# A change to a kernel

A Trainium2 kernel in raw Bass. Each change is traced through the code before it is run; then its result is given, and at the end why.

## The inputs

From the reference program:

~~~python
D_MODEL = 2048
BATCH = 1
SEQ = 256
DEPTH = 1
NSA_HEADS = 8
NSA_KV_HEADS = 2
NSA_GROUP = NSA_HEADS // NSA_KV_HEADS
HEAD_DIM = 128
NSA_DIM = NSA_HEADS * HEAD_DIM
NSA_KV_DIM = NSA_KV_HEADS * HEAD_DIM
CMP_BLOCK = 32
CMP_STRIDE = 16
SEL_BLOCK = 64
SEL_TOPK = 16
WINDOW = 512
WIN_Q_BLOCK = 128
SEL_Q_BLOCK = 64
ROPE_THETA = 10000.0
FORCE_SCORE = 1e9
DN_HEADS = 8
DN_HEAD_DIM = 128
DN_DIM = DN_HEADS * DN_HEAD_DIM
DN_CHUNK = 64
CONV_K = 4
D_FF = -(-(8 * D_MODEL) // (3 * 256)) * 256
NORM_EPS = 1e-6
NEG_INF = -1e30
IN_SPLITS = (NSA_DIM, 6 * NSA_KV_DIM, 3 * NSA_HEADS, 3 * DN_DIM, DN_DIM, DN_HEADS, DN_HEADS, 2 * D_MODEL)
N_IN = sum(IN_SPLITS)
D_MIX = D_MODEL
RWKV_HEAD = 64
RWKV_WIDTH = D_MIX // 2
RWKV_HEADS = RWKV_WIDTH // RWKV_HEAD
DECAY_LORA = 64
AAA_LORA = 64
GATE_LORA = 160
GN_EPS = 64e-5
QK_NOPE = 128
QK_ROPE = 64
V_HEAD = 128
MLA_WIDTH = D_MIX - RWKV_WIDTH
MLA_HEADS = MLA_WIDTH // V_HEAD
Q_LORA = 512
KV_LORA = 512
Q_BLOCK = 128
CONV_W = 3
def setup_inputs(seed=0):
    out = dict(first_inputs(seed))
    for name, value in second_inputs(seed + 1).items():
        if name != "x":
            out[name + "_2"] = value
    return out
def setup_inputs(seed=0):
    import zlib
    import numpy as np
    out = dict(_drawn_inputs(seed))
    spreads = {}
    factors = {'norm1_w': 3.36,
     'dn_norm_w': 6.308,
     'cmp_pe_k': 8.0,
     'cmp_pe_v': 8.0,
     'norm2_w': 3.164,
     'rwkv_w2_2': 30.72,
     'rwkv_k_k_2': 13.705,
     'rwkv_gn_w_2': 10.665,
     'rwkv_gn_b_2': 29.752,
     'mla_q_norm_g_2': 8.0,
     'mla_kv_norm_g_2': 5.349,
     'ffn_conv_b_2': 18.685,
     'rwkv_k_a_2': 2.95,
     'ffn_norm_g_2': 4.994}
    for name, (base, spread) in spreads.items():
        noise = np.random.default_rng([zlib.crc32(name.encode()), seed]).standard_normal(out[name].shape)
        drawn = base * np.exp(spread * noise) if base else spread * noise
        out[name] = jnp.asarray(drawn.astype(out[name].dtype))
    for name, factor in factors.items():
        out[name] = (out[name] * factor).astype(out[name].dtype)
    return out
~~~

## The kernel

This version passes the check below. Parts that the changes do not touch are left out, as marked.

~~~python
import itertools
from contextlib import ExitStack
import numpy as np
import concourse.bass as bass
from concourse import mybir
F32 = mybir.dt.float32
F32R = mybir.dt.float32r
I32 = mybir.dt.int32
ALU = mybir.AluOpType
ACT = mybir.ActivationFunctionType
AX = mybir.AxisListType
MUL, ADD, SUB, MAX = ALU.mult, ALU.add, ALU.subtract, ALU.max
SEQ = 256
DM = 2048
# ... lines 15 to 17 left out
AHEAD = 3
WHOLE = {"cmp_w1_k", "cmp_w1_v", "mla_w_uq_2", "mla_w_ukv_2"}
NEG = -1e30
EPS = 1e-6
Q0, KV0, NG0, DQ0, DZ0, DA0, DB0, MG0 = 0, 1024, 2560, 2584, 5656, 6680, 6688, 6696
# ... lines 23 to 28 stand in the diff
GATES = [("tr", ("PE", 0.9), ("ACT", 0.5)), ("act", ("ACT", 1.9), ("DVE", 1.2)), ("exp", ("ACT", 1.9)), ("sp", ("DVE", 0.7)),
         ("cs", ("PE", 0.45), ("ACT", 0.5), ("DVE", 0.2)), ("kdf", ("ACT", 0.3))]
DELTA = [("tanh", ("ACT", 2.8)), ("silu", ("DVE", 1.7)), ("sq", ("ACT", 1.1)), ("ss", ("PE", 1.75), ("ACT", 2.5)),
         ("rec0", ("DVE", 3.4)), ("rec1", ("DVE", 3.4)), ("nrm", ("DVE", 2.6)), ("gb", ("PE", 0.9), ("ACT", 1.9), ("DVE", 1.4)),
# ... lines 33 to 37 left out
RECUR = [("lw", ("PE", 1.75), ("DVE", 0.9), ("ACT", 2.4)), ("dec", ("DVE", 1.9), ("+POOL", 4.8), ("ACT", 0.4)),
         ("kk", ("PE", 0.45), ("DVE", 0.42), ("ACT", 1.7)), ("nrm", ("DVE", 3.1)), ("em", ("DVE", 1.2)), ("exp", ("ACT", 2.9)),
         ("rk", ("PE", 0.45), ("DVE", 0.42)), ("ar", ("DVE", 2.6)), ("rows", ("PE", 1.3), ("ACT", 1.1))] \
# ... lines 41 to 74 left out
def rep(ap, n):
    return ap.unsqueeze(1).to_broadcast([ap.shape[0], n, ap.shape[1]])
class Count:
    def __init__(self, sem, known):
        self.sem, self.known, self.n, self.at = sem, known, 0, {}
    def inc(self, *name):
        self.n += 1
        if name:
            assert name not in self.at, name
            self.at[name] = self.n
        return 1
    def after(self, *name):
        return 1 if self.known is None else self.known[name]
# ... lines 88 to 90 left out
    def last(self):
        return max(self.n, 1)
# ... lines 93 to 114 left out
        self.ends, self.starts, self.mark = {}, {}, {}
# ... lines 116 to 136 left out
def plan(banks):
# ... lines 138 to 140 left out
    def rows(kind, key, name, kt, cl, k0=0):
# ... lines 142 to 156 left out
    def dn(g):
# ... lines 158 to 223 left out
    last = list(range(RK0 + 256, RK0 + 288)) + [-1] * 32 + list(range(CQ0 + 1024, CQ0 + 1088))
# ... lines 225 to 258 left out
        before = self.freed.get(b)
# ... lines 260 to 349 left out
        start, last = behind(parts, i)
# ... lines 351 to 362 left out
def build(nc, known=None):
# ... lines 364 to 367 left out
    M = len(blocks)
    index = {}
# ... lines 370 to 379 left out
    with ctx:
# ... lines 381 to 394 left out
        def sem(name):
            return ctx.enter_context(nc.semaphore(name))
# ... lines 397 to 399 left out
        hx_ = sb("hx", 32 * SEQ)
# ... lines 401 to 404 left out
        rs_ = sb("rs", SEQ + 16)
# ... lines 406 to 414 left out
        ps = [ctx.enter_context(nc.psum_tensor(f"ps{i}", [128, 512], F32)) for i in range(8)]
        used, hi, lo = count("s_used"), count("s_hi"), count("s_lo")
        mpe, mact, mdve, mpool = count("s_main_pe"), count("s_main_act"), count("s_main_dve"), count("s_main_pool")
# ... lines 418 to 423 left out
        xpool = count("s_mix_pool")
        rpool = [count(f"s_rw{s}_pool") for s in range(STREAMS)]
        ract = [count(f"s_rw{s}_act") for s in range(STREAMS)]
# ... lines 427 to 433 stand in the diff
        d_pos = nc.dram_tensor("in_pos_dram", [128, SEQ], I32, kind="ExternalInput").ap()
        d_lora = nc.dram_tensor("in_lora_dram", [128, 3 * 1024], F32, kind="ExternalInput").ap()
        d_w = nc.dram_tensor("in_w_dram", [total], F32, kind="ExternalInput").ap()
        d_out = nc.dram_tensor("out_0_dram", [128, 16 * SEQ], F32, kind="ExternalOutput").ap()
        xT = shaped(xT_[:, :], 16, SEQ)
        hx, hxr = [shaped(a[:, :], 16, 2, SEQ) for a in (hx_, hr)]
        hhF, hlF, hh, hl = hx[:, :, 0, :], hx[:, :, 1, :], hxr[:, :, 0, :], hxr[:, :, 1, :]
# ... lines 441 to 443 left out
        flat = shaped(hx_[:, :], 32, SEQ)
        yT = shaped(yT_[:, :], 16, SEQ)
        def C(name, a=0, b=None):
            at, n = cols[name]
            return cst[:, at + a:at + (n if b is None else b)]
        ident, ones, bones = C("ident"), C("ones"), C("bones")
        rs, rcol = rs_[:, 0:SEQ], rs_[:, SEQ:SEQ + 2]
# ... lines 451 to 472 left out
        gate = ar.take(2, 24)
# ... lines 474 to 492 left out
        um = ar.take(2, SEQ)
# ... lines 494 to 503 left out
        sqs, acc = ar.take(2, 512), ar.take(512)
# ... lines 505 to 538 left out
        qn, qp, kn = flat[:, 0:8, :], flat[:, 8:12, :], flat[:, 16:24, :]
        vm = shaped(hx_[:, 24 * SEQ:32 * SEQ], 2, 1024)
        rpt = flat[:, 12:14, :]
        Sm = [hx_[:, 12 * SEQ:16 * SEQ], ckvT.rearrange("p a b -> p (a b)")]
        PTm = [shaped(cqT[:, 2 * j:2 * j + 2, :].rearrange("p a b -> p (a b)"), 4, 128) for j in range(2)]
        def P(m):
            return m
        def need(key, *more):
            return [("data", index[key])] + list(more)
        sides = {"gates": [(n, x, need(("dn", 0, 0, 0))) for n, *x in GATES]}
        ready_ = [("gates", len(GATES))]
        names = [n for n, *_ in DELTA]
        sides["cv"] = [(f"conv{j}", [("DVE", 3.0)], need(("dn", g, j, 1), *ready_) + ([("dn", (g - 1) * len(names) + names.index("blk"))] if g else []))
                       for g in range(4) for j in range(3)]
        sides["dn"] = [(n, x, [("cv", 3 * g + 3)] if n == "tanh" else need(("dn", g, 3, 1)) if n == "z" else [])
                       for g in range(4) for n, *x in DELTA]
        sides["nsa"] = [(f"rq{g}", ROPE, need(("q", 2 * g + 1), *ready_)) for g in range(4)] \
            + [("rkc", ROPE, need(("kc", 1))), ("Bkc", [("DVE", 2.9)], []), ("rks", ROPE, need(("ks", 1))), ("rkw", ROPE, need(("kw", 1)))]
        for x in ("kc", "vc"):
            if x == "vc":
                sides["nsa"].append(("Bvc", [("DVE", 2.9)], need((x, 1))))
            sides["nsa"] += [("h" + x, [("PE", 0.2), ("DVE", 1.1)], need(("cmp" + x,))), ("t" + x, [("ACT", 1.0), ("DVE", 0.2)], []),
                             ("c" + x, [("PE", 0.4), ("ACT", 0.4)], [])]
        nsa_names = [n for n, _, _ in sides["nsa"]]
        turns_ = {}
        for name, first, count_, branches in (("nsa", [("nsa", len(sides["nsa"]))], 12, 3),
                                              ("mla", [("mla", 7)], 4, 1)):
            for s in range(2):
                sides[f"{name}{s}"] = []
            for t in range(count_):
                side, n = sides[f"{name}{t % 2}"], t // branches
# ... lines 570 to 615 left out
        last = {}
        before = {}
# ... lines 618 to 620 left out
        for m, (name, _, kt, cl) in enumerate(blocks):
# ... lines 622 to 627 left out
            starts, ends = p.starts.get(m, []), p.ends.get(m, [])
# ... lines 629 to 635 left out
        for m in range(M + 3):
            ends = p.ends.get(m - 1, [])
# ... lines 638 to 645 left out
            work["POOL"].append((m, 0.0, [("used", m - 1)] if 0 < m <= M else [], []))
            x = m + AHEAD
            split_too = x < M and x in order
# ... lines 649 to 654 left out
        places = arrange(work, sides)
# ... lines 656 to 660 left out
        def inv_mask(lev):
            return rep(C("MC", 64 * (lev - 3), 64 * (lev - 2)), 4)
        def small_blocks(Y):
            a = Y.rearrange("p m n -> p (m n)")
# ... lines 665 to 671 stand in the diff
                return "norm2"
            if u.kind == "down" and u.key[1] == 2:
                return ("attn_g", "final_g")[u.key[0] - 1]
# ... lines 675 to 677 left out
        def place_of(u):
            key = u.key
            if u.kind == "gate":
# ... lines 681 to 685 left out
            if u.kind == "up":
                return um[:, key[1] % 2, :]
            if u.kind == "gates":
                return qT[:, 7, :]
            if u.kind == "dn":
# ... lines 691 to 704 left out
        rs_read = {"norm2": index[("mg", 1, 15)], "attn_g": index[("fup", 1, 43)], "ffn_g": index[("rw", 7, 2)],
# ... lines 706 to 712 left out
        def _(e):
            def mm(out, l, r, start, stop):
                return e.matmul(out, l, r, start=start, stop=stop)
            def tr(out, i):
                return e.transpose(out, i, ident)
            def sums(tag):
                e.wait_ge(mpool.sem, mpool.after("acc", tag, 14))
                e.wait_ge(mact.sem, mact.after("sq", tag, 15))
                last = sqs[:, 1, :]
                if tag == "norm1":
                    for n in range(4):
                        a = (acc, last)[n // 2][:, SEQ * (n % 2):SEQ * (n % 2) + SEQ]
                        i = mm(ps[7][:, 0:SEQ], ones, a, n == 0, n == 3)
                else:
                    for c in (0, SEQ)[:2 if tag == "attn_g" else 1]:
                        mm(ps[7][:, c:c + SEQ], ones, acc[:, c:c + SEQ], True, False)
                        i = mm(ps[7][:, c:c + SEQ], ones, last[:, c:c + SEQ], False, True)
                i.then_inc(mpe.sem, mpe.inc("sum", tag))
# ... lines 731 to 772 left out
            def main():
                e.wait_ge(s_c0, 16)
                last = {}
                for u in units:
# ... lines 777 to 779 left out
                    for n, (m, k0, kt, off) in enumerate(u.parts):
# ... lines 781 to 794 left out
                        first, ends = n == 0, n == len(u.parts) - 1
# ... lines 796 to 811 left out
                        else:
                            for k in range(kt):
# ... lines 814 to 816 left out
                                w = slice(at + k * nc_, at + k * nc_ + 128)
                                start, stop = first and k == 0, ends and k == kt - 1
# ... lines 819 to 826 left out
                                for j in (k, k - 1) if k % 2 else ():
                                    w = slice(at + j * nc_, at + j * nc_ + 128)
                                    t = mm(out[:, 0:SEQ], ringl[:, w], moving(u, k0 + j)[0], False, stop and j == k - 1)
                        if off + 128 >= nc_ or u.kind in ("vs", "vw", "uv"):
# ... lines 831 to 837 stand in the diff
                e.wait_ge(mpool.sem, mpool.after("sc", index[("gates",)]))
                for i in range(2):
                    tr(ps[4][:, 128 * i:128 * i + 128], qT[:, 7, 128 * i:128 * i + 128])
                    t = mm(ps[4][:, 256 + i:257 + i], rs[:, 128 * i:128 * i + 128], ident[:, 0:1], True, True)
# ... lines 842 to 846 left out
                mm(ps[3][:, 16:32], ones, g16, True, True).then_inc(gpe.sem, gpe.inc("sums"))
                yield "cs"
# ... lines 849 to 878 left out
            def deltanet():
                take = turns(Rota([5, 6, 7]))
                for g in range(4):
# ... lines 882 to 887 left out
                    for s in range(2):
                        b = take(dact, "rs", s, g)
                        e.wait_ge(dact.sem, dact.after("sq", g))
# ... lines 891 to 895 left out
                    mm(shaped(ps[b][:, :], 4, 128), ones, UG, True, True).then_inc(dpe.sem, dpe.inc("gb", g))
# ... lines 897 to 960 left out
                    e.wait_ge(dpool.sem, dpool.after("sq", g))
# ... lines 962 to 1039 left out
            def rwkv(s):
# ... lines 1041 to 1045 left out
                X, XT, Y = w["X"], w["XT"], w["Y"]
                E, F, yc = w["E"], w["rk"], w["X"].rearrange("p a b -> p (a b)")[:, 0:256]
                sq = w["X"].rearrange("p a b -> p (a b)")[:, 256:512]
# ... lines 1049 to 1053 left out
                        e.wait_ge(ldve.sem, ldve.after("lora"))
# ... lines 1055 to 1077 left out
                    t.then_inc(pc.sem, pc.inc("rows", q))
# ... lines 1079 to 1128 left out
                    e.wait_ge(ac.sem, ac.after("sq", q))
# ... lines 1130 to 1138 left out
                    e.wait_ge(adve.sem, adve.after("sq", c))
# ... lines 1140 to 1191 left out
        def _(e):
            def copy(out, i, scale=1.0):
                return e.activation(out, i, ACT.Copy, scale=scale)
            def taken_in(tag, t):
                if tag == "final_g":
                    copy(flat[:, t, :], xT[:, t, :], scale=C(tag, t, t + 1)).then_inc(mact.sem, mact.inc("hh", tag, t))
                else:
                    copy(hh[:, t, :], xT[:, t, :], scale=C(tag, t, t + 1)).then_inc(mact.sem, mact.inc("hh", tag, t))
                if t >= 2:
                    e.wait_ge(mpool.sem, mpool.after("acc", tag, max(1, t - 2)))
                if tag == "attn_g":
                    e.activation(sqs[:, t % 2, SEQ:2 * SEQ], xT[:, t, :], ACT.Square, scale=C("normf", t, t + 1))\
                        .then_inc(mact.sem, mact.inc())
                e.activation(sqs[:, t % 2, 0:SEQ], xT[:, t, :], ACT.Square).then_inc(mact.sem, mact.inc("sq", tag, t))
            def root(tag, before=None):
                e.wait_ge(mpe.sem, mpe.after("sum", tag))
                if before is not None:
                    e.wait_ge(mpool.sem, mpool.after("sc", before))
                e.activation(rtmp if tag == "attn_g" else rs, ps[7][:, 0:SEQ], ACT.Sqrt, scale=1.0 / DM, bias=C("eps"))\
                    .then_inc(mact.sem, mact.inc("rt", tag))
            def parts_of_y(block_, i, h, gates_):
                for c, name in gates_:
                    e.wait_ge(c.sem, c.after(*name))
                for k in range(0, 8, 2):
                    copy(h[:, k:k + 2, :], yT[:, 8 * i + k:8 * i + k + 2, :])\
                        .then_inc(mact.sem, mact.inc("yh", block_, i, k))
            def evac0(u):
# ... lines 1219 to 1225 left out
                if u.kind in ("vs", "vw"):
                    e.wait_ge(gact.sem, gact.after("rcol"))
                    for i in range(2):
                        c = copy((vs if u.kind == "vs" else vw)[:, i, :], ps[u.bank][:, SEQ * i:SEQ * i + SEQ], scale=rcol[:, i:i + 1])
                        c.then_inc(mact.sem, mact.inc("free", u.i) if i else mact.inc())
                    return
                if u.kind == "uv":
                    a = key[0]
                    copy(vm[:, :, 256 * a:256 * a + 256], shaped(ps[u.bank][:, :], 2, SEQ)).then_inc(mact.sem, mact.inc("free", u.i))
                    return
                if u.kind in ("cmpkc", "cmpvc"):
                    if u.kind == "cmpvc":
                        e.wait_ge(npe.sem, npe.after("x", "kc"))
                    copy(hidT[0:33, :], ps[u.bank][0:33, 0:128]).then_inc(mact.sem, mact.inc("free", u.i))
                    return
                if u.kind == "gate":
# ... lines 1242 to 1244 left out
                    elif f == 2:
                        e.wait_ge(mpool.sem, mpool.after("gp"))
# ... lines 1247 to 1267 left out
                elif u.kind == "lora":
                    e.wait_ge(mpool.sem, mpool.after("pads"))
                elif u.kind == "rw":
                    q, j = key
                    if q >= 2 * STREAMS:
                        e.wait_ge(rpe[q % STREAMS].sem, rpe[q % STREAMS].after("rows", q - 2 * STREAMS))
                    else:
                        e.wait_ge(mpool.sem, mpool.after("pads2"))
                elif u.kind == "lat" and key[0] in (0, 4):
                    e.wait_ge(ldve.sem, ldve.after("pos" if key[0] == 0 else "cos"))
                copy(place_of(u), src).then_inc(mact.sem, mact.inc("free" if one_half(u) else "half", u.i))
            def evac1(u):
# ... lines 1280 to 1285 left out
                elif u.kind == "mg":
                    t = key[0] * 16 + key[1]
                    e.wait_ge(mpool.sem, mpool.after("sc", u.i))
                    e.activation(sg[t % 4], sg[t % 4], ACT.Tanh, scale=0.5).then_inc(mact.sem, mact.inc("sig", t))
                elif u.kind == "up" and key[0] == 1:
                    e.wait_ge(mdve.sem, mdve.after("m", key[1]))
                    copy(mixh[:, key[1], :], mixT[:, key[1], :]).then_inc(mact.sem, mact.inc("mixh", key[1]))
            def evac2(u):
                if u.kind == "gate" and u.key[0] == 2:
                    tanh_of(u)
                elif u.kind == "fup":
# ... lines 1297 to 1299 left out
                    copy(ah[:, at, :], alF[:, at, :]).then_inc(mact.sem, mact.inc("ah", f, t))
            def tanh_of(u):
                f, t = u.key
                c, name = (mpool, ("sc", u.i)) if f == 1 else (mdve, ("conv", t))
# ... lines 1304 to 1306 left out
                e.activation(tb[:, t % 4, :], cb[:, t % 4, :], ACT.Tanh, scale=0.5)\
                    .then_inc(mact.sem, mact.inc("tanh", u.i))
            def split(m):
                if m >= M or m not in order:
                    return
                k = order[m]
                n = blocks[m][2] * len(blocks[m][3])
                o, g = (m % RING) * BLK, (k % HIGH) * BLK
                e.wait_ge(s_ring[m % RING], 16 * (m // RING + 1))
                if k >= HIGH:
                    e.wait_ge(used.sem, used.after(split_[k - HIGH]))
                copy(high[:, g:g + n], ring[:, o:o + n]).then_inc(hi.sem, hi.inc(m))
# ... lines 1319 to 1330 stand in the diff
                    e.activation(sqs[:, j % 2, :], xT_[:, 512 * j:512 * j + 512], ACT.Square)\
                        .then_inc(mact.sem, mact.inc("sq", "norm1", 2 * j + 1))
                squares(0)
                squares(1)
                for m in range(M + 3):
                    yield m - 0.5
                    for u in p.ends.get(m - 1, []):
                        if u.i in SUMS:
                            root(SUMS[u.i], rs_read.get(SUMS[u.i]))
                        evac0(u)
                    for u in p.ends.get(m - 2, []):
                        if SUMS.get(u.i) == "attn_g":
                            e.wait_ge(mdve.sem, mdve.after("m2"))
                            e.activation(rs, rs, ACT.Sqrt, scale=1.0 / DM, bias=C("eps")).then_inc(mact.sem, mact.inc("rt2"))
                        evac1(u)
                    for u in p.ends.get(m - 3, []):
# ... lines 1347 to 1352 stand in the diff
                    if m == mark["up0"]:
                        parts_of_y(1, 0, yh[0], [(nact, ("o", 3))])
                    if m == mark["up1"]:
                        parts_of_y(1, 1, yh[1], [(ddve, ("y", 3))])
                    if m == mark["out1"]:
# ... lines 1358 to 1364 stand in the diff
                copy(gl, shaped(ps[4][:, 0:256], 2, 128)[:, :, 0:40]).then_inc(gact.sem, gact.inc("gl"))
                copy(rcol, ps[4][:, 256:258]).then_inc(gact.sem, gact.inc("rcol"))
                yield "tr"
                e.wait_ge(gact.sem, gact.after("gl"))
                e.activation(gate, gl[:, :, 0:24], ACT.Tanh, scale=0.5).then_inc(gact.sem, gact.inc("gate"))
                e.activation(beta, gl[:, :, 32:40], ACT.Tanh, scale=0.5).then_inc(gact.sem, gact.inc("beta"))
# ... lines 1371 to 1375 left out
                e.activation(sp2, sp2, ACT.Ln, bias=C("ones", 0, 1)).then_inc(gact.sem, gact.inc("ln"))
                yield "exp"
                gc16 = gct.rearrange("p a b -> p (a b)")
                e.wait_ge(gpe.sem, gpe.after("sums"))
                copy(gc16, ps[3][:, 0:16]).then_inc(gact.sem, gact.inc("gct"))
                copy(ngc.rearrange("p a b -> p (a b)"), ps[3][:, 0:16], scale=-1.0).then_inc(gact.sem, gact.inc("ngc"))
                yield "cs"
# ... lines 1383 to 1385 left out
            def deltanet():
# ... lines 1387 to 1390 left out
                for g in range(4):
# ... lines 1392 to 1395 left out
                    e.activation(tm, cv, ACT.Tanh, scale=0.5).then_inc(dact.sem, dact.inc("tanh", g))
                    yield "tanh"
                    e.wait_ge(ddve.sem, ddve.after("silu", g))
                    e.activation(tm[:, 0:4, :], cv[:, 0:4, :], ACT.Square, scale=0.5).then_inc(dact.sem, dact.inc("sq", g))
                    yield "sq"
                    for s in range(2):
                        b, _ = rota.take()
                        e.wait_ge(dpe.sem, dpe.after("ss", s, g))
                        e.activation(tm[:, 2 * s:2 * s + 2, :], shaped(ps[b][:, :], 2, SEQ), ACT.Sqrt,
                                     scale=(128.0, 1.0)[s], bias=C(("eps128", "eps")[s]))\
                            .then_inc(dact.sem, dact.inc("rs", s, g))
# ... lines 1407 to 1446 left out
                    e.wait_ge(mpool.sem, mpool.after("sc", index[("dn", g, 3, 1)]))
                    e.activation(tm[:, 4:6, :], zr[g % 2], ACT.Tanh, scale=0.5).then_inc(dact.sem, dact.inc("z", g))
# ... lines 1449 to 1458 left out
            def nsa_first():
                def compress(key, is_k):
# ... lines 1461 to 1465 left out
                    if is_k:
                        copy(kc, ps[3][:, 0:32], scale=0.5).then_inc(nact.sem, nact.inc("c", key))
# ... lines 1468 to 1495 left out
            def lora():
# ... lines 1497 to 1507 left out
            def rwkv(s):
# ... lines 1509 to 1513 left out
                yc, sq = [w["X"].rearrange("p a b -> p (a b)")[:, a:a + 256] for a in (0, 256)]
                rs = w["XT"].rearrange("p a b -> p (a b)")[:, 0:256]
# ... lines 1516 to 1542 left out
                    e.wait_ge(pc.sem, pc.after("rows", q))
# ... lines 1544 to 1573 left out
                    e.activation(sq, yc, ACT.Square).then_inc(ac.sem, ac.inc("sq", q))
# ... lines 1575 to 1578 left out
                        .then_inc(ac.sem, ac.inc("rs", q))
# ... lines 1580 to 1584 left out
                        .then_inc(aact.sem, aact.inc("rs", c))
# ... lines 1586 to 1612 left out
        def _(e):
            def tt(out, a, b, op):
                return e.tensor_tensor(out, a, b, op)
# ... lines 1616 to 1621 left out
            def low_of(tag, t):
                e.wait_ge(mact.sem, mact.after("hh", tag, t))
                stt(hl[:, t, :], xT[:, t, :], C(tag, t, t + 1), hh[:, t, :], MUL, SUB).then_inc(mdve.sem, mdve.inc("hl", tag, t))
            def inverse_root(tag):
                r = rtmp if tag == "attn_g" else rs
                e.wait_ge(mact.sem, mact.after("rt", tag))
                e.reciprocal(r, r).then_inc(mdve.sem, mdve.inc() if tag == "attn_g" else mdve.inc("rs", tag))
                if tag == "attn_g":
                    e.wait_ge(mdve.sem, mdve.last())
                    tt(rs, r, r, MUL).then_inc(mdve.sem, mdve.inc())
                    e.wait_ge(mdve.sem, mdve.last())
                    tt(rs, rs, ps[7][:, SEQ:2 * SEQ], MUL).then_inc(mdve.sem, mdve.inc("m2"))
            def parts_of_y(block_, i, h, low):
                for k in range(0, 8, 2):
                    a = slice(8 * i + k, 8 * i + k + 2)
                    e.wait_ge(mact.sem, mact.after("yh", block_, i, k))
                    tt(low[:, k:k + 2, :], yT[:, a, :], h[:, k:k + 2, :], SUB).then_inc(mdve.sem, mdve.inc("yl", block_, i, k))
            def rest(u, dst):
                e.wait_ge(mact.sem, mact.after("half", u.i))
                tt(dst, dst, ps[u.bank][:, SEQ:2 * SEQ], ADD).then_inc(mdve.sem, mdve.inc("free", u.i))
            def evac0(u):
# ... lines 1643 to 1645 left out
                if u.kind == "up":
# ... lines 1647 to 1649 left out
                    e.wait_ge(mact.sem, mact.after("sig", 16 * part + t))
                    e.wait_ge(mdve.sem, mdve.last())
                    if part == 0:
                        stt(mixT[:, t, :], s, 1.0, um[:, t % 2, :], ADD, MUL).then_inc(mdve.sem, mdve.inc("sg", t))
                    else:
                        stt(s, s, 1.0, um[:, t % 2, :], ADD, MUL).then_inc(mdve.sem, mdve.inc())
# ... lines 1656 to 1676 left out
            def evac1(u):
# ... lines 1678 to 1683 left out
                elif u.kind == "gate":
# ... lines 1685 to 1687 left out
                    e.wait_ge(mpool.sem, mpool.after("sc", u.i))
# ... lines 1689 to 1693 left out
                elif u.kind == "fup":
                    f, t = key
                    at = t % 32 if t < 32 else t - 32
                    e.wait_ge(mpool.sem, mpool.after("sc", u.i))
                    stt(alF[:, at, :], tb[:, t % 4, :], 0.5, ub[:, t % 4, :], MUL, MUL).then_inc(mdve.sem, mdve.inc("v", f, t))
                elif u.kind == "up" and key[0] == 1:
                    t = key[1]
                    e.wait_ge(mact.sem, mact.after("mixh", t))
                    tt(mixl[:, t, :], mixT[:, t, :], mixh[:, t, :], SUB).then_inc(mdve.sem, mdve.inc("mixl", t))
            def evac2(u):
                if u.kind == "gate" and u.key[0] == 2:
                    tb_of(u)
                elif u.kind == "fup":
                    f, t = u.key
                    at = t % 32 if t < 32 else t - 32
                    e.wait_ge(mact.sem, mact.after("ah", f, t))
                    tt(al[:, at, :], alF[:, at, :], ah[:, at, :], SUB).then_inc(mdve.sem, mdve.inc("al", f, t))
            def tb_of(u):
                f, t = u.key
                e.wait_ge(mact.sem, mact.after("tanh", u.i))
                stt(tb[:, t % 4, :], tb[:, t % 4, :], 1.0, cb[:, t % 4, :], ADD, MUL).then_inc(mdve.sem, mdve.inc("tb", f, t))
            def split(m):
                if m >= M or m not in order:
                    return
                n = blocks[m][2] * len(blocks[m][3])
                o, g = (m % RING) * BLK, (order[m] % HIGH) * BLK
                e.wait_ge(hi.sem, hi.after(m))
                tt(ringl[:, o:o + n], ring[:, o:o + n], high[:, g:g + n], SUB).then_inc(lo.sem, lo.inc(m))
            def main():
# ... lines 1723 to 1729 stand in the diff
                    for u in p.ends.get(m - 1, []):
                        if u.i in SUMS:
                            inverse_root(SUMS[u.i])
                        evac0(u)
                    for u in p.ends.get(m - 2, []):
                        evac1(u)
                        if SUMS.get(u.i) == "attn_g":
                            e.wait_ge(mact.sem, mact.after("rt2"))
                            e.reciprocal(rs, rs).then_inc(mdve.sem, mdve.inc())
                            e.wait_ge(mdve.sem, mdve.last())
                            tt(rs, rs, rtmp, MUL).then_inc(mdve.sem, mdve.inc("rs", "attn_g"))
                    for u in p.ends.get(m - 3, []):
                        evac2(u)
                    yield m
                    split(m + AHEAD)
                    if m == mark["ffn1"]:
                        tt(C("attn_g"), C("attn_g"), C("normf"), MUL).then_inc(mdve.sem, mdve.inc("gains"))
                    if m == mark["up0"]:
                        parts_of_y(1, 0, yh[0], yl[:, 0:8, :])
                    if m == mark["up1"]:
                        parts_of_y(1, 1, yh[1], yl[:, 8:16, :])
                    if m == mark["out1"]:
# ... lines 1752 to 1762 stand in the diff
                ts(gate, gate, 0.5, 0.5, MUL, ADD).then_inc(gdve.sem, gdve.inc())
                e.wait_ge(gdve.sem, gdve.last())
                for i in range(2):
                    g3 = gate[:, i, :].rearrange("p (h b) -> p h b", b=3)[:, :, 0]
                    ts1(g3, g3, C("anyv", i, i + 1), MUL).then_inc(gdve.sem, gdve.inc())
                ts(beta, beta, 0.5, 0.5, MUL, ADD).then_inc(gdve.sem, gdve.inc())
                tt(sp1, gl[:, :, 24:32], rep(C("dt_bias"), 2), ADD).then_inc(gdve.sem, gdve.inc())
# ... lines 1770 to 1779 left out
                stt(gdec, sp1, -1.0, rep(ea, 2), MUL, MUL).then_inc(gdve.sem, gdve.inc("gdec"))
                yield "sp"
                e.wait_ge(gpe.sem, gpe.after("sums"))
# ... lines 1783 to 1789 left out
            def invert(pc, vc_, rota, X, XT, LT, Y, tag):
                columns, rows_, x, t_ = small_blocks(Y)
                e.wait_ge(vc_.sem, vc_.last())
                tt(X, LT, rep(C("B8"), 4), MUL).then_inc(vc_.sem, vc_.inc())
# ... lines 1794 to 1796 left out
                tt(rows_, over(columns.rearrange("p m i -> p (m i)"), 7), rep(C("E8", 0, 7), 28), MUL).then_inc(vc_.sem, vc_.inc("blk", tag))
                e.tensor_copy(x, rep(C("E8"), 4)).then_inc(vc_.sem, vc_.inc())
# ... lines 1799 to 1802 left out
                for k in range(7):
                    e.wait_ge(vc_.sem, vc_.last())
                    tt(t_[:, :, k:7], f[:, :, k:7, k], x[:, :, k:k + 1].to_broadcast([128, 4, 7 - k]), MUL).then_inc(vc_.sem, vc_.inc())
# ... lines 1806 to 1808 left out
                tt(XT.rearrange("p m (b i) -> p m b i", i=8), x.unsqueeze(2).to_broadcast([128, 4, 16, 8]),
                   shaped(C("B8"), 16, 8).unsqueeze(1).to_broadcast([128, 4, 16, 8]), MUL).then_inc(vc_.sem, vc_.inc())
# ... lines 1811 to 1835 left out
            def convs():
                for g in range(4):
                    R = raw[g % 2]
                    for s in range(3):
# ... lines 1840 to 1844 left out
                        e.wait_ge(mpool.sem, mpool.after("sc", index[("dn", g, s, 1)]))
# ... lines 1846 to 1856 left out
            def deltanet():
                rota = Rota([5, 6, 7])
                for g in range(4):
# ... lines 1860 to 1867 left out
                    e.wait_ge(dact.sem, dact.after("rs", 1, g))
                    for k in range(2):
                        e.reciprocal(tm[:, 2 * k:2 * k + 2, :], tm[:, 2 * k:2 * k + 2, :]).then_inc(ddve.sem, ddve.inc())
# ... lines 1871 to 1927 left out
                    oc, sq, zz = tm[:, 0:2, :], tm[:, 2:4, :], tm[:, 4:6, :]
# ... lines 1929 to 1992 left out
            def nsa(s):
                scale = 128 ** -0.5
# ... lines 1995 to 2066 left out
            def lora():
# ... lines 2068 to 2083 left out
            def rwkv(s):
# ... lines 2085 to 2091 left out
                yc, rs = X.rearrange("p a b -> p (a b)")[:, 0:256], XT.rearrange("p a b -> p (a b)")[:, 0:256]
                ec = 0.5 * float(np.exp(-0.5))
                for q in range(s, 8, STREAMS):
# ... lines 2095 to 2112 left out
                    for c in range(2):
                        cs = slice(128 * c, 128 * c + 128)
# ... lines 2115 to 2130 left out
                    for c in range(2):
                        cs = slice(128 * c, 128 * c + 128)
# ... lines 2133 to 2176 left out
                    e.wait_ge(ac.sem, ac.after("rs", q))
# ... lines 2178 to 2181 left out
                    tt(yT[:, q, :], yc, rs, MUL).then_inc(vc_.sem, vc_.inc("yr", q))
                    yield "fin"
            def mla_first():
                def rope(buf, key, nt):
                    e.wait_ge(ape.sem, ape.after("rope", key))
                    tmp = rpt[:, 0:nt, :]
                    tt(tmp, shaped(ps[7][:, 0:nt * SEQ], nt, SEQ), rep(sin2, nt), MUL).then_inc(adve.sem, adve.inc("rope1", key))
                    tt(buf, buf, rep(cos2, nt), MUL).then_inc(adve.sem, adve.inc())
# ... lines 2190 to 2192 left out
                e.wait_ge(mpool.sem, mpool.after("sc", index[("lat", 7)]))
                for c, src, gain in ((0, cqT, "qn"), (1, ckvT, "kvn")):
# ... lines 2195 to 2197 left out
                    tt(yT[:, 4:8, :], src, src, MUL).then_inc(adve.sem, adve.inc("sq", c))
                    yield "lsq"
                    e.wait_ge(aact.sem, aact.after("rs", c))
                    r = yT[:, 4, :]
                    e.reciprocal(r, r).then_inc(adve.sem, adve.inc())
# ... lines 2203 to 2215 left out
            def mla(s):
                scale = 192 ** -0.5
                bank = (7, 2)[s]
                for n in range(s, 4, 2):
# ... lines 2220 to 2224 left out
                    if n == 1:
                        e.wait_ge(used.sem, used.after(units[index[("uv", 3)]].end()))
# ... lines 2227 to 2241 left out
                    e.reciprocal(smb2[:, s, :], smb2[:, s, :]).then_inc(adve.sem, adve.inc())
# ... lines 2243 to 2249 left out
        def _(e):
            def tt(out, a, b, op):
                return e.tensor_tensor(out, a, b, op)
            def evac0(u):
                tag = summed_in(u)
                if normed(u):
                    e.wait_ge(mdve.sem, mdve.after("free", u.i))
                    if u.i in NORMS:
                        e.wait_ge(mdve.sem, mdve.after("rs", NORMS[u.i]))
                    d = place_of(u)
                    tt(d, d, rs, MUL).then_inc(mpool.sem, mpool.inc("sc", u.i))
                elif tag and 1 <= u.key[-1] < 15:
                    t = u.key[-1]
                    n = 2 * SEQ if tag == "attn_g" else SEQ
                    e.wait_ge(mact.sem, mact.after("sq", tag, t))
                    if t > 1:
                        e.wait_ge(mpool.sem, mpool.last())
                    tt(acc[:, 0:n], sqs[:, 0, 0:n] if t == 1 else acc[:, 0:n], sqs[:, t % 2, 0:n], ADD)\
                        .then_inc(mpool.sem, mpool.inc("acc", tag, t))
            def main():
# ... lines 2270 to 2272 left out
                for j in range(1, 7):
                    e.wait_ge(mact.sem, mact.after("sq", "norm1", 2 * j + 1))
                    if j > 1:
                        e.wait_ge(mpool.sem, mpool.last())
                    tt(acc, sqs[:, 0, :] if j == 1 else acc, sqs[:, j % 2, :], ADD)\
                        .then_inc(mpool.sem, mpool.inc("acc", "norm1", 2 * j + 2))
                for m in range(M + 1):
                    yield m - 0.5
                    for u in p.ends.get(m - 1, []):
                        evac0(u)
                        if SUMS.get(u.i) == "attn_g":
                            for w in ws:
                                for r in w["raw"]:
                                    e.memset(r[:, :, 0:1], 0.0).then_inc(mpool.sem, mpool.inc())
                                e.memset(w["Vp"], 0.0).then_inc(mpool.sem, mpool.inc())
                                e.memset(w["SAp"], 0.0).then_inc(mpool.sem, mpool.inc())
                            mpool.also("pads2")
                    yield m
                    if m == mark["main2"]:
                        e.wait_ge(used.sem, used.after(m - 1))
                        e.memset(lraw[:, :, 0:1], 0.0).then_inc(mpool.sem, mpool.inc("pads"))
# ... lines 2294 to 2303 stand in the diff
                    e.wait_ge(dact.sem, dact.after("eg", g))
                    e.wait_ge(ddve.sem, ddve.after("cv", g))
                    for h in range(2):
# ... lines 2307 to 2312 left out
                    tt(tm[:, 2:4, :], tm[:, 0:2, :], tm[:, 0:2, :], MUL).then_inc(dpool.sem, dpool.inc("sq", g))
                    yield "o"
            def mix():
                for q in range(8):
                    a = raw_of(q)
                    for j in range(3):
                        e.wait_ge(mpool.sem, mpool.after("sc", index[("rw", q, j)]))
# ... lines 2320 to 2358 left out
            weave(main(), [Side(n, places["POOL"][n], g) for n, g in (
                ("dn", deltanet()), ("mx", mix()), ("rw0", rwkv(0)), ("rw1", rwkv(1)))])
        @block.sync
        def _(e):
            def load(m):
                if m >= M:
                    return
                n = blocks[m][2] * len(blocks[m][3])
                slot = (m % RING) * BLK
                if m >= RING:
                    e.wait_ge(used.sem, used.after(m - RING))
# ... lines 2370 to 2379 stand in the diff
                    e.wait_ge(used.sem, used.after(mark["main2"] - 1))
                    e.dma_start(posi[:, :], d_pos).then_inc(s_pos, 16)
# ... lines 2382 to 2392 stand in the diff
    out = np.zeros((128, n), np.float32)
    def put(name, a):
        at, w = cols[name]
# ... lines 2396 to 2401 left out
    put("ident", np.eye(128, dtype=np.float32))
    put("ones", np.ones((128, 128), np.float32))
# ... lines 2404 to 2452 left out
def kernel(**inputs):
# ... lines 2454 to 2471 left out
    lora = np.zeros((128, 3, 1024), np.float32)
# ... lines 2473 to 2486 left out
~~~

## The check

Each version is built for the chip and then run in the instruction-level simulator with its race detector on. The run must end, and the outputs must be finite and agree with the reference within bounds. A version can fail by a data race, a semaphore race, a deadlock, NaN or inf, wrong values, a read of memory that it has not written, or a refusal by the build. The simulator fills memory that was never written with NaN and refuses most reads of bytes that still belong to an earlier tile.

## Change 1, to the kernel above

~~~diff
--- before.py
+++ after.py
@@ -23,6 +23,7 @@
 RK0, CQ0 = 3072, 3360
 LOTS = [(0, 16), (16, 32), (32, 44)]
 STREAMS = 2
+FIRST = [(0, 2), (2, 2), (4, 4), (8, 4), (12, 4)]
 TILE, TILE4, TILE33, ROWS = 0.348, 0.432, 0.23, 0.72
 INVERSE = [("blk", ("DVE", 1.6), ("PE", 0.35)), ("inv0", ("DVE", 4.3))] \
     + [(f"inv{lev}{x}", ("PE", 0.9), ("DVE", 0.45 if x == "a" or lev == 6 else 1.0 if lev == 5 else 1.2)) for lev in range(3, 7) for x in "ab"]
@@ -427,7 +428,7 @@
         rdve = [count(f"s_rw{s}_dve") for s in range(STREAMS)]
         ape, aact, adve = count("s_mla_pe"), count("s_mla_act"), count("s_mla_dve")
         s_cst, s_c0, s_pos, s_out, s_lw = sem("s_cst"), sem("s_c0"), sem("s_pos"), sem("s_out"), sem("s_lw")
-        s_x = [sem(f"s_x{i}") for i in range(4)]
+        s_x = [sem(f"s_x{i}") for i in range(len(FIRST))]
         s_ring = [sem(f"s_ring{i}") for i in range(RING)]
         d_cst = nc.dram_tensor("in_cst_dram", [128, NC], F32, kind="ExternalInput").ap()
         d_x = nc.dram_tensor("in_x_dram", [128, 16 * SEQ], F32, kind="ExternalInput").ap()
@@ -665,7 +666,7 @@
             return shaped(a[:, 0:28], 4, 7), shaped(a[:, 32:32 + 196], 28, 7), shaped(a[:, 256:288], 4, 8), shaped(a[:, 288:316], 4, 7)
         NORMS = {index[("gates",)]: "norm1", index[("gate", 1, 0)]: "norm2", index[("lora", 0)]: "attn_g",
                  index[("gate", 2, 0)]: "ffn_g"}
-        SUMS = {index[("dn", 0, 0, 0)]: "norm1", index[("gate", 1, 0)]: "norm2", index[("lora", 0)]: "attn_g",
+        SUMS = {index[("dn", 0, 0, 1)]: "norm1", index[("gate", 1, 0)]: "norm2", index[("lora", 0)]: "attn_g",
                 index[("gate", 2, 0)]: "ffn_g"}
         def summed_in(u):
             if u.kind == "wo":
@@ -831,7 +832,17 @@
                             t.then_inc(used.sem, used.inc(m))
                     if u.i in SUMS:
                         sums(SUMS[u.i])
-                sums("final_g")
+                e.wait_ge(mpool.sem, mpool.after("acc", "final_g", 14))
+                e.wait_ge(mact.sem, mact.after("sq", "final_g", 15))
+                for c in range(2):
+                    cs = slice(128 * c, 128 * c + 128)
+                    mm(ps[7][:, c:c + 1], acc[:, cs], ones[:, 0:1], True, False)
+                    i = mm(ps[7][:, c:c + 1], sqs[:, 1, cs], ones[:, 0:1], False, True)
+                i.then_inc(mpe.sem, mpe.inc("sum", "final_g"))
+                e.wait_ge(mdve.sem, mdve.after("rcol"))
+                for c in range(2):
+                    i = mm(ps[7][:, SEQ + 128 * c:SEQ + 128 * c + 128], rcol[:, c:c + 1].to_broadcast([128, 128]), ident, True, True)
+                i.then_inc(mpe.sem, mpe.inc("rows"))
                 yield M
             def gates():
                 e.wait_ge(s_cst, 16)
@@ -1319,12 +1330,12 @@
             def main():
                 e.wait_ge(s_c0, 16)
                 copy(sg[1][:, 0:1], C("eps")).then_inc(mact.sem, mact.inc())
-                for i in range(4):
+                for i, (a, n) in enumerate(FIRST):
                     e.wait_ge(s_x[i], 16)
-                    for t in range(4 * i, 4 * i + 4):
+                    for t in range(a, a + n):
                         copy(hh[:, t, :], xT[:, t, :], scale=C("norm1", t, t + 1)).then_inc(mact.sem, mact.inc("hh", "norm1", t))
-                    if i < AHEAD:
-                        split(i)
+                    if a + n in (2, 8, 12):
+                        split(a // 4)
                 def squares(j):
                     if j >= 2:
                         e.wait_ge(mpool.sem, mpool.after("acc", "norm1", 2 * max(1, j - 2) + 2))
@@ -1347,6 +1358,8 @@
                         evac2(u)
                     yield m
                     split(m + AHEAD)
+                    if m == M - 8:
+                        e.activation(um[:, 0, 0:1], C("eps"), ACT.Sqrt).then_inc(mact.sem, mact.inc())
                     if m < 3:
                         squares(2 * m + 2)
                         squares(2 * m + 3)
@@ -1358,7 +1371,8 @@
                         parts_of_y(2, 1, y2[1][:, :, 0, :], [(aact, ("o", 3))])
                     if m == mark["out0"]:
                         parts_of_y(2, 0, y2[0][:, :, 0, :], [(rpool[s], ("y", 8 - STREAMS + s)) for s in range(STREAMS)])
-                root("final_g", rs_read["final_g"])
+                e.wait_ge(mpe.sem, mpe.after("sum", "final_g"))
+                e.activation(rcol, ps[7][:, 0:2], ACT.Sqrt, scale=1.0 / DM, bias=C("eps")).then_inc(mact.sem, mact.inc("rt", "final_g"))
             def gates():
                 e.wait_ge(gpe.sem, gpe.after("gl"))
                 e.wait_ge(s_cst, 16)
@@ -1723,7 +1737,7 @@
                 e.wait_ge(s_c0, 16)
                 for t in range(16):
                     low_of("norm1", t)
-                    if t % 4 == 3 and t // 4 < AHEAD:
+                    if t + 1 in (2, 8, 12):
                         split(t // 4)
                 for m in range(M + 3):
                     yield m - 0.5
@@ -1752,11 +1766,12 @@
                         parts_of_y(2, 1, y2[1][:, :, 0, :], y2[1][:, :, 1, :])
                     if m == mark["out0"]:
                         parts_of_y(2, 0, y2[0][:, :, 0, :], y2[0][:, :, 1, :])
-                inverse_root("final_g")
-                e.wait_ge(mdve.sem, mdve.last())
-                for k in range(0, 10, 2):
+                e.wait_ge(mact.sem, mact.after("rt", "final_g"))
+                e.reciprocal(rcol, rcol).then_inc(mdve.sem, mdve.inc("rcol"))
+                e.wait_ge(mpe.sem, mpe.after("rows"))
+                for k in range(0, 16, 2):
                     e.wait_ge(mact.sem, mact.after("hh", "final_g", 15))
-                    tt(flat[:, k:k + 2, :], flat[:, k:k + 2, :], rep(rs, 2), MUL).then_inc(mdve.sem, mdve.inc("o", k))
+                    tt(flat[:, k:k + 2, :], flat[:, k:k + 2, :], rep(ps[7][:, SEQ:2 * SEQ], 2), MUL).then_inc(mdve.sem, mdve.inc("o", k))
             def gates():
                 e.wait_ge(s_cst, 16)
                 e.wait_ge(gact.sem, gact.after("beta"))
@@ -2294,10 +2309,6 @@
                     if m == mark["ffn2"]:
                         e.wait_ge(used.sem, used.after(m - 1))
                         e.memset(gp[:, :, 0:2], 0.0).then_inc(mpool.sem, mpool.inc("gp"))
-                e.wait_ge(mdve.sem, mdve.after("rs", "final_g"))
-                e.wait_ge(mact.sem, mact.after("hh", "final_g", 15))
-                for k in (12, 14, 10):
-                    tt(flat[:, k:k + 2, :], flat[:, k:k + 2, :], rep(rs, 2), MUL).then_inc(mpool.sem, mpool.inc("o", k))
             def deltanet():
                 e.wait_ge(s_cst, 16)
                 for g in range(4):
@@ -2370,10 +2381,11 @@
                 e.dma_start(ring[:, slot:slot + n], d_w[offs[m]:offs[m] + 128 * n].rearrange("(p n) -> p n", p=128))\
                     .then_inc(s_ring[m % RING], 16)
             e.dma_start(cst[:, 0:NC0], d_cst[:, 0:NC0]).then_inc(s_c0, 16)
-            for i in range(4):
-                c = slice(4 * SEQ * i, 4 * SEQ * (i + 1))
+            for i, (t, n) in enumerate(FIRST):
+                c = slice(SEQ * t, SEQ * (t + n))
                 e.dma_start(xT_[:, c], d_x[:, c]).then_inc(s_x[i], 16)
-                load(i)
+                if i < 4:
+                    load(i)
             e.dma_start(cst[:, NC0:NC], d_cst[:, NC0:NC]).then_inc(s_cst, 16)
             for m in range(4, M):
                 if m == mark["main2"] + RING - 1:
@@ -2382,11 +2394,10 @@
                     e.dma_start(lw0, d_lora[:, 0:1024]).then_inc(s_lw, 16)
                     e.dma_start(lw12, d_lora[:, 1024:3072]).then_inc(s_lw, 16)
                 load(m)
-            for j, ends in enumerate(([(mdve, 2)], [(mdve, 6)], [(mdve, 8), (mpool, 10)], [(mpool, 14)])):
-                for c, k in ends:
-                    e.wait_ge(c.sem, c.after("o", k))
-                e.dma_start(d_out[:, 1024 * j:1024 * j + 1024], hx_[:, 1024 * j:1024 * j + 1024]).then_inc(s_out, 16)
-            e.wait_ge(s_out, 64)
+            for t, n in ((0, 4), (4, 4), (8, 4), (12, 2), (14, 2)):
+                e.wait_ge(mdve.sem, mdve.after("o", t + n - 2))
+                e.dma_start(d_out[:, SEQ * t:SEQ * (t + n)], hx_[:, SEQ * t:SEQ * (t + n)]).then_inc(s_out, 16)
+            e.wait_ge(s_out, 80)
     return blocks, {name: c.at for name, c in counts.items()}, total
 def constants(inp):
     cols, n = layout()
~~~

### Trace

1. The hunks, in order.
   - `FIRST` is a new list of five (tile, count) pairs, and `s_x` grows from 4 to 5 semaphores.
   - `SUMS` moves the norm1 entry from unit ("dn",0,0,0) to ("dn",0,0,1).
   - PE's tail replaces `sums("final_g")` with token-major sums in ps[7] columns 0:2 and a row broadcast in columns 256:512.
   - ACT's start loops over `FIRST`, with new split positions.
   - ACT gains a one-element Sqrt into `um[:, 0, 0:1]` at m == M-8.
   - ACT's tail writes `rcol`, not `rs`.
   - DVE's start has new split positions, and its tail does the reciprocal of `rcol` and all eight products.
   - Pool's three final products go.
   - SP loads x in five pieces and stores the output in five pieces, with s_out awaited at 80.

2. Do the five pieces cover x? (0,2),(2,2),(4,4),(8,4),(12,4) cover tiles 0-1, 2-3, 4-7, 8-11 and 12-15, which is 16. SP issues x0, load 0, x1, load 1, x2, load 2, x3, load 3, x4; `if i < 4: load(i)` keeps load(4) for the later `range(4, M)`. Each s_x[i] gets one DMA of 16, and ACT waits for 16 on each before copying tiles a to a+n-1. No piece is read before its own wait, and `squares` comes after all five.

3. Splits on ACT: a+n takes 2, 4, 8, 12, 16. The test passes at 2 (a=0, split(0)), 8 (a=4, split(1)) and 12 (a=8, split(2)). On DVE, t+1 = 2, 8, 12 gives t//4 = 0, 1, 2. The same three blocks are split as before. Can DVE and ACT block each other? DVE's split(0) waits for hi of block 0, which ACT issues after hh 0 and 1 and the ring wait on load 0. SP issued load 0 right after x0. At t=7 and t=11 the order is the same on both engines. No cycle forms.

4. The norm1 sum. PE waits for `mpool.after("acc", "norm1", 14)` and sq 15. ACT issues squares(6) and squares(7) at m=2 after `yield m`, and its root for a unit ending in block b runs at m=b+1. The old position worked, so the end block of dn(0,0,0) is at least 2; a later unit leaves more room. On Pool the j loop precedes its main loop, so the accumulation does not depend on rs.

5. Who needs rs before the moved sum? Pool's first normed unit waits for `mdve.after("rs", "norm1")` at the gates unit. PE's gates side waits for `mpool.after("sc", index[("gates",)])`, yet that side is still keyed on `need(("dn", 0, 0, 0))`. Could the side be woven ahead of the sum at dn(0,0,1)? PE executes the sum right after that unit's parts. If both halves end in one block, the sum still precedes the side, and ACT's and DVE's roots run in the same `p.ends` loop before the next yield. The release test `off + 128 >= nc_` shows that a block may hold several 128-column units, but not whether the (0,0,0)/(0,0,1) pair is two such columns. The block layout and `arrange` are left out, so this is not proved. With different end blocks, a side placed early on ACT could wait on gpe "gl" ahead of root, and that would be a cycle.

6. Other waits between the two halves: the dn evacuation on ACT and DVE frees the banks with `mact`/`mdve` increments, not with Pool's "sc". So PE can reach dn(0,0,1) without rs as far as the printed lines go.

7. PE's tail, arithmetic. `mm(ps[7][:, c:c + 1], acc[:, cs], ones[:, 0:1], True, False)` has stationary [128 features, 128 tokens] and moving [128,1], so it gives per-token sums on the token's partition. The second matmul adds sqs[:, 1, cs], tile 15 (15 % 2 = 1). acc after 14 holds tiles 0 to 14. For c=1 the start flag clears the bits of the whole bank, but column 0's group is complete and the Trainium skill's page on PSUM says that only bits, not data, are cleared. All is fp32, and a one-column moving operand is used already in `ident[:, 0:1]`.

8. The chain in the tail: PE increments "sum"; ACT waits for it and writes `rcol` = sqrt(ps[7][:, 0:2]/2048 + eps), shape [128,2], SBUF columns 256:258 of rs_. DVE waits for "rt" and takes the reciprocal in place, incrementing `mdve.inc("rcol")`. PE waits for that, then writes columns 256:384 and 384:512. DVE waits for "rows" and reads them. Do two engines touch bank 7 at once? ACT's read ends before "rt", DVE's reciprocal follows, and PE's second writes follow that. DVE's reads follow PE's completion. Every pair is ordered.

9. Row values: lhsT is rcol[:, c] broadcast along 128 columns and rhs is ident, so out[m, n] = sum over k of rcol[k]·ident[k, n] = rcol[n] on every partition. That is the row layout the old rs had. The stationary operand steps by 0 along the free dimension, with partitions still in dim 0; a later dim is an element step. The skill does not list 0 as illegal.

10. Names: `mdve` "rcol" is new and distinct from `gact` "rcol", so the duplicate assertion holds. `mdve` "o" takes 0, 2, …, 14 once each. "rs","final_g" loses its producer, and its printed consumer on Pool is removed as well. Dropping `rs_read["final_g"]` is matched by rs no longer being written; rcol's earlier printed readers are ACT's own vs and vw copies, long before.

11. DVE's products read flat (SBUF) and one PSUM operand, `rep(ps[7][:, SEQ:2 * SEQ], 2)`, shape [128,2,256], which is one PSUM input as the skill's PSUM page demands. hh 15 of final_g covers all sixteen ACT copies into flat. Pool's removed block carried waits only for its own products.

12. Stores: (0,4) waits for o 2, (4,4) for 6, (8,4) for 10, (12,2) for 12, (14,2) for 14. Each covers the last pair of its piece, and DVE runs the pairs in order. Five DMAs give 80. s_out is awaited only in full, so no partial count can mislead.

13. The added Sqrt at M-8 writes one column of `um`. Is anything live there? um's printed readers are DVE's "up" gates, far before the last down blocks, and ACT has since waited on later `mdve` increments. Whether the arena hands those bytes to a late FFN buffer stands in left-out lines; nothing printed shows it. The value sqrt(1e-6) is finite, and the increment is unnamed on ACT's own counter.

14. Weighing: the tail chain ACT, DVE, PE, DVE is fully waited, and the values and layouts agree. The riskiest new access is the DVE read of the ps[7] rows, closed by `e.wait_ge(mpe.sem, mpe.after("rows"))`. The open points are the gates side against the moved norm1 sum (a deadlock if the halves end in separate blocks) and um's aliasing. Neither is shown to fail by a printed line. The forecast is a pass.

Verdict before the run: it passes the check (chance of passing: 77 in 100).

### Result

The version deadlocked.

~~~text
DeadlockException: Deadlock detected!
simulate(): machine quiescent with 61 timeline(s) still parked — deadlock:
  core 0 I-161: parked on SemWait { wait: SyncWait { sync_type: semaphore, id: 106, ant_name: Some("s_main_pool"), wait_mode: sem_ge_imm, wait_value: Some(7), wait_reg: None }, receive_overhead_ns: 29 }
  core 0 I-17670: parked on SemWait { wait: SyncWait { sync_type: semaphore, id: 107, ant_name: Some("s_gate_pe"), wait_mode: sem_ge_imm, wait_value: Some(1), wait_reg: None }, receive_overhead_ns: 4 }
~~~

## Trying a fix

Step 5 found it: the side is still keyed to `("dn", 0, 0, 0)`. PE's `s_main_pool` 7 is likely "sc" of gates, after six "acc" increments; ACT's `s_gate_pe` 1 is "gl". Neither reaches the moved sum and root. Only two of 61 parked timelines are printed.

~~~diff
--- before.py
+++ after.py
@@ -547,5 +547,5 @@
         def need(key, *more):
             return [("data", index[key])] + list(more)
-        sides = {"gates": [(n, x, need(("dn", 0, 0, 0))) for n, *x in GATES]}
+        sides = {"gates": [(n, x, need(("dn", 0, 0, 1))) for n, *x in GATES]}
         ready_ = [("gates", len(GATES))]
         names = [n for n, *_ in DELTA]
~~~

The gates side now depends on the same unit as the norm1 entry of `SUMS`, so PE's sum and ACT's root again precede it, as in the passing kernel. The convolutions already need `("dn", 0, 0, 1)`. The side moves later in `arrange`, which could disturb a left-out bank or placement limit. The new final norm and the write to `um` have not been reached yet and could hide another fault. A pass is more likely. Chance of passing: 79 in 100.

The patched version passed the check.

The run confirms that keying the gates side to the moved sum's unit ends the deadlock; the patched version was not run on a chip. It cures the fault and keeps the whole change, giving up only the side's earlier release. That PE had not reached its sum was a guess at left-out placement. "The convolutions already need `("dn", 0, 0, 1)`" holds only for conv0 of g = 0; the key is `("dn", g, j, 1)`.

## Why change 1 failed

The deciding rule comes from the code: a side that waits on rs must come after the sum in PE's order and after the root in ACT's. Releasing the side no earlier than the unit whose sum makes rs is how this code secures that. In the kernel before the change, `SUMS` and the side's `need` named the same unit, and that tie protected them.

A chip would hang too: the semaphore can never reach 7, and the skill's debugging page lists unsatisfiable waits as a cause of hangs.

The trace in hindsight. Step 5 reached the right place and the right cycle, then let it go: "The block layout and `arrange` are left out, so this is not proved". Step 14 then forecast a pass. The printed code already showed the mismatch: one edit moved the sum, while the line that releases its consumer kept the old unit. Nothing printed tied the side to the new sum, and that missing tie was the finding.

Step 5 also asserted, without a printed yield to support it, that "If both halves end in one block, the sum still precedes the side". It left out that PE's wait ahead of its own sum would close a cycle as well.

Step 6 looked only at the dn evacuations and passed over the side that waits for "sc" on the same PE queue.

The `um` write of step 13 is still in the patched version, which passed, so the check found no fault in it.

To carry over. When a producer moves to a later unit of a static schedule, check that every side waiting on its result is keyed to the new unit or a later one, or is otherwise placed after it. A side released at the old unit can block the producer itself, or a later step of the chain that makes the result, when it runs on the same engine.
